# A change to a kernel

A Trainium2 kernel in Tile for eight cores. Each change is traced through the code before it is run; then its result is given, and at the end why.

## The inputs

From the reference program:

~~~python
D_MODEL = 1024
BATCH = 1
SEQ = 256
DEPTH = 2
HEAD_DIM = 64
ATTN_SCALE = HEAD_DIM ** -0.5
SWA_HEADS = D_MODEL // 128
SWA_KV_HEADS = SWA_HEADS // 4
SWA_GROUP = SWA_HEADS // SWA_KV_HEADS
SWA_WINDOW = 128
SWA_BLOCK = 128
SC_WIDTH = D_MODEL // 2
SC_KSIZE = 3
MOBA_HEADS = D_MODEL // 128
MOBA_BLOCK = 256
MOBA_TOPK = 3
MOBA_QCHUNK = 32
N_ALIBI_HEADS = SWA_HEADS + MOBA_HEADS
FFN_HIDDEN = -(-8 * D_MODEL // (3 * 256)) * 256
ALPHA = (2 * DEPTH) ** 0.25
BETA = (8 * DEPTH) ** -0.25
LN_EPS = 1e-5
A_Q = SWA_HEADS * HEAD_DIM
A_KV = SWA_KV_HEADS * HEAD_DIM
C_QKV = MOBA_HEADS * HEAD_DIM
PROJ_SIZES = (A_Q, A_KV, A_KV,
              SC_WIDTH, SC_WIDTH, SC_WIDTH,
              C_QKV, C_QKV, C_QKV,
              D_MODEL, D_MODEL, D_MODEL)
PROJ_SPLITS = tuple(int(s) for s in np.cumsum(PROJ_SIZES)[:-1])
PROJ_WIDTH = int(sum(PROJ_SIZES))
kernel_name = 'hybrid_swa_shortconv_moba_deepnorm'
_drawn_inputs = setup_float32
def setup_float32(seed: int = 0) -> dict:
    key = jax.random.key(0)
    ks = jax.random.split(key, 16)
    f32 = jnp.float32
    nrm = lambda k, shape, s: jax.random.normal(k, shape, f32) * s
    L = DEPTH
    br_in = SWA_HEADS * HEAD_DIM
    return {
        'x': jax.random.normal(ks[0], (BATCH, SEQ, D_MODEL), f32),
        'w_in': nrm(ks[1], (L, D_MODEL, PROJ_WIDTH), D_MODEL ** -0.5),
        'attn_sinks': nrm(ks[2], (L, SWA_HEADS), 0.5),
        'conv_w': nrm(ks[3], (L, SC_KSIZE, SC_WIDTH), SC_KSIZE ** -0.5),
        'w_branch_a': nrm(ks[4], (L, br_in, D_MODEL), br_in ** -0.5 * BETA),
        'w_branch_b': nrm(ks[5], (L, SC_WIDTH, D_MODEL), SC_WIDTH ** -0.5 * BETA),
        'w_branch_c': nrm(ks[6], (L, MOBA_HEADS * HEAD_DIM, D_MODEL), (MOBA_HEADS * HEAD_DIM) ** -0.5 * BETA),
        'w_out': nrm(ks[7], (L, D_MODEL, D_MODEL), D_MODEL ** -0.5 * BETA),
        'ln1_g': 1.0 + nrm(ks[8], (L, D_MODEL), 0.02),
        'ln1_b': nrm(ks[9], (L, D_MODEL), 0.02),
        'w_ffn_gate': nrm(ks[10], (L, D_MODEL, FFN_HIDDEN), D_MODEL ** -0.5 * BETA),
        'w_ffn_up': nrm(ks[11], (L, D_MODEL, FFN_HIDDEN), D_MODEL ** -0.5 * BETA),
        'w_ffn_down': nrm(ks[12], (L, FFN_HIDDEN, D_MODEL), FFN_HIDDEN ** -0.5 * BETA),
        'ln2_g': 1.0 + nrm(ks[13], (L, D_MODEL), 0.02),
        'ln2_b': nrm(ks[14], (L, D_MODEL), 0.02),
    }
def setup_float32(seed=0):
    import zlib
    import numpy as np
    out = dict(_drawn_inputs(seed))
    spreads = {}
    factors = {'attn_sinks': 8.0}
    for name, (base, spread) in spreads.items():
        noise = np.random.default_rng([zlib.crc32(name.encode()), seed]).standard_normal(out[name].shape)
        drawn = base * np.exp(spread * noise) if base else spread * noise
        out[name] = jnp.asarray(drawn.astype(out[name].dtype))
    for name, factor in factors.items():
        out[name] = (out[name] * factor).astype(out[name].dtype)
    return out
def setup_inputs():
    return {k: jnp.asarray(v).astype(jnp.bfloat16) for k, v in setup_float32(0).items()}
~~~

## The kernel

This version passes the check below. Parts that the changes do not touch are left out, as marked.

~~~python
from contextlib import ExitStack
import numpy as np
import concourse.bass as bass
from concourse import mybir
BF = mybir.dt.bfloat16
F32 = mybir.dt.float32
A = mybir.AluOpType
AF = mybir.ActivationFunctionType
AX = mybir.AxisListType
GROUPS = [list(range(8))]
ALPHA = 4.0 ** 0.25
EPS = 1e-5
# ... lines 13 to 28 left out
def hs(t):
    return slice(t * 128, (t + 1) * 128)
class K:
    def __init__(self, tc, ins, outs, st):
        self.tc, self.nc, self.ins, self.out = tc, tc.nc, ins, outs[0]
# ... lines 34 to 37 left out
        self.recv = []
        self.sent = 0
    def w(self, shape, dt=BF, name="w"):
        self.n += 1
        return self.wp.tile(list(shape), dt, name=f"{name}_{self.n}")
    def ps(self, shape, dt=F32):
        return self.pp.tile(list(shape), dt, name="ps", tag="ps", bufs=8)
# ... lines 45 to 53 stand in the diff
            d = {}
# ... lines 55 to 64 stand in the diff
        i, ap = [(k, a) for k, (t, a) in enumerate(self.recv) if t is dst][0]
        s = self.cc.sems[i]
        d = ap.rearrange("p j a f -> p j (a f)") if len(ap.shape) == 4 else ap
        inc = self.cc.remote_dma_broadcast_einops(d, src, remote_sem=s, repeat=pat, sizes=sizes)
        self.cc.wait_inc(s, inc, acquire=[ap])
    def feat(self, dst, src, j):
        self.send(dst, src, "R (q j) f -> S (R q) j f", q=16, j=j)
    def dma(self, out, in_, after=None):
        r = self.nc.sync.dma_start(out=out, in_=in_)
        if after is not None:
            self.tc.add_manual_dep(
                r.ins, after.ins.name,
                mybir.DependencyInfo(mybir.DependencyClass.Sync, mybir.DependencyReason.DATA), reason="pace",
            )
        return r
    def warm(self, n):
        p = self.ps([128, 512])
        for i in range(n):
            self.nc.tensor.matmul(p[:], self.wz[:, 0:128], self.wz[:], start=True, stop=True)
    def load_x(self):
        nc, ins = self.nc, self.ins
        self.x = self.w([128, 2, 1024], BF, "x")
        for t in range(2):
            self.dma(self.x[:, t, :], ins["x"][0, hs(t), :])
# ... lines 89 to 101 stand in the diff
        nc.gpsimd.dma_start(out=self.sk[:], in_=ins["attn_sinks"][:, :].rearrange("l o -> o l").to_broadcast([128, 2]))
        self.cwb = self.w([64, 2, 3], BF, "cwb")
        nc.gpsimd.dma_start(out=self.cwb[:], in_=ins["conv_w"].rearrange("l k c -> c l k"))
    def wslice(self, l, off, n):
        return self.ins["w_in"][l].rearrange("(p j) c -> p j c", j=8)[:, :, bass.ds(off, n)]
    def load_wa(self, l, after=()):
        pid, kv = self.pid, self.kv
        wa = self.tmp([128, 8, 3, 128], BF, "wa", bufs=1)
        it = iter(list(after) + [None] * 6)
        for i in range(3):
            src = pid * 64 if i == 0 else kv * 64 + (512 + 128 * (i - 1))
            self.dma(wa[:, :, i, 0:64], self.wslice(l, src, 64), next(it))
            self.dma(wa[:, :, i, 64:128], self.wslice(l, pid * 64 + (2304 + 512 * i), 64), next(it))
        return wa
    def load_wc(self, l, after=()):
        wc = self.tmp([128, 8, 192], BF, "wc", bufs=1)
        it = iter(list(after) + [None] * 3)
        for i in range(3):
            self.dma(wc[:, :, i * 64 : i * 64 + 64], self.wslice(l, self.pid * 64 + (768 + 512 * i), 64), next(it))
        return wc
    def load_wg(self, l, after=()):
        wg = self.tmp([128, 8, 3, 128], BF, "wg", bufs=1)
        it = iter(list(after) + [None] * 3)
        for i, c in enumerate((1, 0, 2)):
            self.dma(wg[:, :, i, :], self.wslice(l, self.pid * 128 + (3840 + 1024 * c), 128), next(it))
        return wg
    def load_br(self, l, after=()):
        ins = self.ins
        br = {}
        it = iter(list(after) + [None] * 4)
        for c in "bac":
            br[c] = self.tmp([128, 4, 128], BF, "br" + c, bufs=1)
            self.dma(br[c][:], ins["w_branch_" + c][l].rearrange("(p j) c -> p j c", j=4), next(it))
        wo = self.tmp([128, 8, 128], BF, "wo", bufs=1)
        self.dma(wo[:], ins["w_out"][l].rearrange("(p j) c -> p j c", j=8), next(it))
        return br, wo
    def load_gu(self, l, after=()):
        gu = self.tmp([128, 8, 704], BF, "gu", bufs=1)
        it = iter(list(after) + [None] * 4)
        for j in (0, 4):
            for i, nm in enumerate(("w_ffn_gate", "w_ffn_up")):
                src = self.ins[nm][l].rearrange("(p j) c -> p j c", j=8)
                self.dma(gu[:, j : j + 4, i * 352 : (i + 1) * 352], src[:, j : j + 4, :], next(it))
        return gu
    def load_dn(self, l, after=()):
        dn = self.tmp([128, 22, 128], BF, "dn", bufs=1)
        src = self.ins["w_ffn_down"][l].rearrange("(r i) c -> r i c", r=8)
        it = iter(list(after) + [None] * 8)
        for r in range(8):
            d = dn[16 * r : 16 * r + 16, :, :]
            self.dma(d[:, 0:16, :].rearrange("q (m j) c -> q m (j c)", m=2),
                     src[r, 0:256, :].rearrange("(m q j) c -> q m (j c)", m=2, q=16), next(it))
            self.dma(d[:, 16:22, :].rearrange("q j c -> q (j c)"),
# ... lines 155 to 166 stand in the diff
    def setup_early(self):
        nc = self.nc
        self.wz = self.w([128, 512], BF, "wz")
        nc.vector.memset(self.wz[:], 0.0)
        self.warm(9)
        self.idf = self.w([128, 128], F32, "idf")
        self.idb = self.w([128, 128], BF, "idb")
        nc.gpsimd.memset(self.idf[:], 0.0)
        nc.gpsimd.affine_select(out=self.idf[:], in_=self.idf[:], compare_op=A.not_equal, fill=1.0,
                                base=0, pattern=[[-1, 128]], channel_multiplier=1)
        nc.vector.tensor_copy(self.idb[:], self.idf[:])
        self.ones = self.w([128, 1], BF, "ones")
# ... lines 179 to 197 stand in the diff
        nc.gpsimd.iota(d[:, 0:128], pattern=[[-1, 128]], base=0, channel_multiplier=1, allow_small_or_imprecise_dtypes=True)
        nc.gpsimd.iota(d[:, 128:384], pattern=[[-1, 256]], base=128, channel_multiplier=1, allow_small_or_imprecise_dtypes=True)
# ... lines 200 to 205 left out
        return d
    def setup_bias2(self):
# ... lines 208 to 217 stand in the diff
        for l in range(2):
            self.L.append([self.w([128, 2, 128 * (t + 1) + 1], F32, "L") for t in range(2)])
            for t in range(2):
                n = 128 * (t + 1)
                nc.vector.tensor_copy(self.L[l][t][:, 0, n : n + 1], self.sk[:, l : l + 1])
                nc.vector.memset(self.L[l][t][:, 1, n : n + 1], -FAR)
        self.cw = self.w([64, 2, 3], F32, "cw")
        nc.vector.tensor_copy(self.cw[:], self.cwb[:])
    def setup_ln(self):
        nc = self.nc
        self.g = self.w([128, 4, 2], F32, "g")
        nc.vector.tensor_copy(self.g[:], self.ownb[:])
        self.hg = self.w([128, 4, 2], F32, "hg")
        nc.vector.tensor_scalar(self.hg[:], self.ownb[:], 0.5, None, op0=A.mult)
        self.ag = self.w([128, 4, 2], F32, "ag")
# ... lines 233 to 255 stand in the diff
        nc = self.nc
        xT = [self.w([128, 8, 128], name="xT") for _ in range(2)]
        for t in range(2):
            ps = self.ps([128, 8, 128], BF)
            v = self.x[:, t, :].rearrange("q (p j) -> q j p", j=8)
            for j in range(8):
                nc.tensor.transpose(ps[:, j, :], v[:, j, :], self.idb[:])
            nc.vector.tensor_copy(xT[t][:, 0:4, :], ps[:, 0:4, :])
            nc.scalar.copy(xT[t][:, 4:8, :], ps[:, 4:8, :])
        return xT
    def resid0(self):
        nc = self.nc
        ps = self.ps([128, 2, 128], BF)
        for t in range(2):
            nc.tensor.transpose(ps[:, t, :], self.xo[:, t, :], self.idb[:])
        res = [self.w([128, 128], F32, "res") for _ in range(2)]
        rg = [self.w([128, 128], F32, "rg") for _ in range(2)]
        for t in range(2):
# ... lines 274 to 298 stand in the diff
        tot = self.tmp([128, 2 * k], F32, "tot", bufs=4)
        nc.vector.tensor_reduce(tot[:], SS[:].rearrange("p r f -> p f r"), axis=AX.X, op=A.add)
        v = self.tmp([128, k], F32, "v", bufs=4)
        for t in range(k):
            nc.vector.scalar_tensor_tensor(v[:, t : t + 1], tot[:, t : t + 1], tot[:, t : t + 1], tot[:, k + t : k + t + 1],
                                           op0=A.mult, op1=A.subtract, reverse1=True)
# ... lines 305 to 335 stand in the diff
            nc.scalar.activation(rg[:], res[:], AF.Copy, scale=self.gcol(self.g, n + 1))
        return res, rg
    def zstage_a(self, n, ps, res, rg, Z):
        nc = self.nc
        zg = self.tmp([128, 128], BF, "zg", bufs=4)
        r = nc.vector.scalar_tensor_tensor(zg[:], ps[:], self.gcol(self.hg, n), rg[:], op0=A.mult, op1=A.add)
        self.feat(Z, zg[:], 8)
        zb = self.tmp([128, 2, 128], BF, "zb", bufs=2)
        nc.vector.scalar_tensor_tensor(zb[:, 0, :], ps[:], 0.5, res[:], op0=A.mult, op1=A.add)
        nc.scalar.activation(zb[:, 1, :], zb[:, 0, :], AF.Square)
        return (ps, res, zb), r
    def zstage_b(self, zs, S):
        nc = self.nc
        st = self.ps([128, 2, 2])
        for i in range(2):
# ... lines 351 to 417 stand in the diff
            nc.vector.tensor_tensor_reduce(out=L[:, h, 0:n], in0=s[:, h, :], in1=self.bias[t][:, h, :], scale=0.125,
                                           scalar=-3e38, op0=A.add, op1=A.max, accum_out=mx[:, h : h + 1])
        nm = self.tmp([128, 2], F32, "nm")
        nc.vector.scalar_tensor_tensor(nm[:], mx[:], -1.0, self.nsink[:, l, :], op0=A.mult, op1=A.min)
        P = self.tmp([128, 2, n + 1], BF, f"P{t}", bufs=1)
        sm = self.tmp([128, 2], F32, "sm")
        for h in range(2):
            nc.scalar.activation(P[:, h, :], L[:, h, :], AF.Exp, bias=nm[:, h : h + 1], accum_out=sm[:, h : h + 1])
        return P, sm
    def norm(self, sm):
        nc = self.nc
        rv = self.tmp([128, 2], F32, "rv")
        nc.vector.reciprocal(rv[:], sm[:])
        dg = self.tmp([128, 2, 128], BF, "dg")
        for h in range(2):
            nc.vector.tensor_scalar(dg[:, h, :], self.idb[:], rv[:, h : h + 1], None, op0=A.mult)
        return dg
    def pv_a(self, t, P, dg):
# ... lines 436 to 450 left out
    def pv_b(self, t, pt, Y):
# ... lines 452 to 455 left out
        for h in range(2):
            for k in range(t + 1):
                nc.tensor.matmul(y[:, h, :], self.vt[k][:, h * 64 : h * 64 + 128], pt[:, h, k, :], start=i == 0, stop=i == last)
                i += 1
        ys = self.tmp([64, 2, 128], BF, "ys", bufs=2)
# ... lines 461 to 510 stand in the diff
        return gt
    def br_ac(self, br, gt, Y):
        nc = self.nc
        p = self.ps([128, 2, 128])
        for i, c in enumerate("ac"):
            for j in range(4):
                nc.tensor.matmul(p[:, i, :], br[c][:, j, :], Y[:, j, i, :], start=i == 0 and j == 0, stop=i == 1 and j == 3)
        s = self.tmp([128, 2, 128], F32, "sac")
        nc.vector.scalar_tensor_tensor(s[:], gt[:, 1:3, :], 1.0, p[:], op0=A.add, op1=A.mult)
        nc.vector.tensor_tensor(s[:, 0, :], s[:, 0, :], s[:, 1, :], op=A.add)
        return s
    def br_b(self, t, br, gt, Y, s, M):
        nc = self.nc
        p = self.ps([128, 128])
        for j in range(4):
            nc.tensor.matmul(p[:], br["b"][:, j, :], Y[:, j, hs(t)], start=j == 0, stop=j == 3)
        mb = self.tmp([128, 128], F32, "mb")
        nc.vector.scalar_tensor_tensor(mb[:], gt[:, 0, :], 1.0, p[:], op0=A.add, op1=A.mult)
        m = self.tmp([128, 128], BF, "m")
        r = nc.vector.tensor_tensor(m[:], s[:, 0, :], mb[:], op=A.add)
        self.feat(M, m[:], 8)
        return r
    def wout(self, wo, M):
# ... lines 534 to 553 stand in the diff
        t, q = tq
        i0, i1 = PIECES[m]
        M = 16 * (i1 - i0)
        h = self.tmp([128, 128], BF, "h", bufs=6)
        r = nc.vector.scalar_tensor_tensor(h[:M, :], t[:M, :], 1.0, q[:M, :], op0=A.add, op1=A.mult)
        self.feat(H, h[:M, :], i1 - i0)
# ... lines 560 to 567 left out
    def down_tok(self, dn, H):
        nc = self.nc
        p = self.ps([128, 128])
        for (i0, i1), h in zip(PIECES, H):
# ... lines 572 to 690 stand in the diff
        res = [self.ln_res(2 * l, z32[0], ln0), self.ln_res(2 * l, z32[1], ln1)]
        return res, ev
    def final(self, dn, res):
        nc = self.nc
        R = self.R[1]
        rp = self.ps([128, 2, 128])
        for t in range(2):
            nc.tensor.transpose(rp[:, t, :], res[t][0][:], self.idf[:])
# ... lines 699 to 702 left out
        for i, nm in enumerate(("ln2_g", "ln2_b")):
            self.dma(gbc[:, i, :], self.ins[nm][1:2, :].to_broadcast([128, 1024]))
        zs = []
# ... lines 706 to 717 left out
        lns = [None, None]
# ... lines 719 to 723 left out
                nc.vector.tensor_scalar(o[:, s], zf[:, s], lns[t]["mean"][:, 0:1], lns[t]["rs"][:], op0=A.subtract, op1=A.mult)
# ... lines 725 to 729 left out
        lns[0] = self.ln_a(R["s2"][0], 1)
# ... lines 731 to 735 left out
        lns[1] = self.ln_a(R["s2"][1], 1)
        part(0, 1, 2)
        for c in range(2):
            for k in range(3):
# ... lines 740 to 787 stand in the diff
        k = K(tc, ins, outs, st)
        k.alloc_recv()
        k.cc = st.enter_context(
            tc.collective(replica_groups=GROUPS, shared_outs=[a for _, a in k.recv], sems=len(k.recv))
# ... lines 792 to 794 left out
~~~

## The check

Each version is built for the chip and then run in the instruction-level simulator with its race detector on. The run must end, and the outputs must be finite and agree with the reference within bounds. A version can fail by a data race, a semaphore race, a deadlock, NaN or inf, wrong values, a read of memory that it has not written, or a refusal by the build. The simulator fills memory that was never written with NaN and refuses most reads of bytes that still belong to an earlier tile. Tile gives a tile its slot at its first write; tiles of one tag take their slots in the order in which the code first writes them, while other ready work may be reordered; a deadlock over slots is found when the kernel is built.

## Change 1, to the kernel above

~~~diff
--- before.py
+++ after.py
@@ -45,9 +45,9 @@
     def tmp(self, shape, dt, tag, bufs=2):
         return self.tp.tile(list(shape), dt, name=tag, tag=tag, bufs=bufs)
     def alloc_recv(self):
-        def r(shape, dt=BF, extra=0):
-            t = self.w(shape[:-1] + [shape[-1] + extra], dt, "rcv")
-            self.recv.append((t, t[:, :, 0 : shape[-1]] if extra else t[:]))
+        def r(shape, dt=BF):
+            t = self.w(shape, dt, "rcv")
+            self.recv.append((t, t[:]))
             return t
         self.R = []
         for l in range(2):
@@ -55,10 +55,10 @@
             d["yb"] = r([128, 4, 256])
             d["yac"] = [r([128, 4, 2, 128]) for _ in range(2)]
             d["m"] = [r([128, 8, 128]) for _ in range(2)]
-            d["z"] = [r([128, 8, 128], extra=2 * (1 - t)) for t in range(2)]
+            d["z"] = [r([128, 8, 128]) for _ in range(2)]
             d["s"] = r([128, 8, 4], F32)
             d["h"] = [[r([128, i1 - i0, 128]) for i0, i1 in PIECES] for _ in range(2)]
-            d["z2"] = [r([128, 8, 128], extra=2 * (1 - t) * (1 - l)) for t in range(2)]
+            d["z2"] = [r([128, 8, 128]) for _ in range(2)]
             d["s2"] = r([128, 8, 4], F32) if l == 0 else [r([128, 8, 2], F32) for _ in range(2)]
             self.R.append(d)
     def send(self, dst, src, pat, **sizes):
@@ -89,13 +89,14 @@
         self.pid = nc.sync.partition_id()
         self.kv = self.pid // 4
     def load_slopes(self):
-        nc, pid = self.nc, self.pid
+        nc = self.nc
+        pid = nc.scalar.partition_id()
         tab = np.zeros((8, 2), np.float32)
         for r in range(8):
             tab[r] = [-8.0 * 2.0 ** (-8.0 * (r + 1) / 16), -8.0 * 2.0 ** (-8.0 * (r + 9) / 16)]
         tab = nc.inline_tensor(tab, name="slopes")
         self.slope = self.w([128, 2], F32, "slope")
-        self.dma(self.slope[:], tab[bass.ds(pid, 1), :].to_broadcast([128, 2]))
+        nc.scalar.dma_start(out=self.slope[:], in_=tab[bass.ds(pid, 1), :].to_broadcast([128, 2]))
     def load_small_pool(self):
         nc, ins = self.nc, self.ins
         self.sk = self.w([128, 2], BF, "sk")
@@ -155,12 +156,13 @@
                      src[r, 256:352, :].rearrange("(q j) c -> q (j c)", q=16))
         return dn
     def load_ln(self):
-        ins, pid = self.ins, self.pid
+        nc, ins = self.nc, self.ins
+        pid = nc.gpsimd.partition_id()
         self.lnb = self.w([128, 4, 2, 8], BF, "lnb")
         self.ownb = self.w([128, 4, 2], BF, "ownb")
         for i, nm in enumerate(("ln1_g", "ln1_b", "ln2_g", "ln2_b")):
-            self.dma(self.ownb[:, i, :], ins[nm][:, bass.ds(pid * 128, 128)].rearrange("l c -> c l"))
-            self.dma(self.lnb[:, i, :, :], ins[nm].rearrange("l (p j) -> p l j", j=8))
+            nc.gpsimd.dma_start(out=self.ownb[:, i, :], in_=ins[nm][:, bass.ds(pid * 128, 128)].rearrange("l c -> c l"))
+            nc.gpsimd.dma_start(out=self.lnb[:, i, :, :], in_=ins[nm].rearrange("l (p j) -> p l j", j=8))
     def load_xo(self):
         self.xo = self.w([128, 2, 128], BF, "xo")
         self.dma(self.xo[:], self.ins["x"][0].rearrange("(t p) c -> p t c", p=128)[:, :, bass.ds(self.pid * 128, 128)])
@@ -179,19 +181,13 @@
         nc.vector.memset(self.ones[:], 1.0)
         self.mh = self.w([128, 2], F32, "mh")
         nc.vector.memset(self.mh[:], -0.5)
-        self.qa, self.qc = self.w([128, 256], BF, "qa"), self.w([128, 256], BF, "qc")
         self.vt = [self.w([128, 192], BF, "vt") for _ in range(2)]
-        self.X = self.w([128, 2, 128], BF, "X")
+        self.X = self.w([128, 2, 2], BF, "X")
         self.u = self.w([64, 258], F32, "u")
-        for t in (self.qa[:], self.qc[:], self.X[:], self.vt[0][:, 128:192], self.vt[1][:, 128:192],
-                  self.u[:, 0:2]):
+        for t in (self.vt[0][:, 128:192], self.vt[1][:, 128:192], self.u[:, 0:2]):
             nc.vector.memset(t, 0.0)
-        self.town = self.w([128, 3, 128], BF, "town")
-        self.gb = self.w([128, 8, 128], BF, "gb")
-        self.T = {k: self.w([128, n, 128], BF, "T" + k) for k, n in
-                  (("qk", 2), ("c", 2), ("g", 3), ("f0", 2), ("f1", 2), ("f2", 2))}
-        for t in (self.town, self.gb, *self.T.values()):
-            nc.vector.memset(t[:], 0.0)
+        self.town = self.w([128, 3, 2], BF, "town")
+        self.gb = self.w([128, 3, 8, 2], BF, "gb")
     def setup_bias(self):
         nc = self.nc
         d = self.w([128, 640], F32, "dist")
@@ -208,10 +204,11 @@
         nc, d = self.nc, self.dist
         self.bias = [self.w([128, 2, 128 * (t + 1)], F32, "bias") for t in range(2)]
         s = self.slope
-        nc.vector.tensor_scalar(self.bias[0][:, 0, :], d[:, 0:128], s[:, 0:1], None, op0=A.mult)
-        nc.vector.tensor_scalar(self.bias[0][:, 1, :], d[:, 0:128], s[:, 1:2], None, op0=A.mult)
-        nc.vector.tensor_scalar(self.bias[1][:, 0, :], d[:, 384:640], s[:, 0:1], None, op0=A.mult)
-        nc.vector.tensor_scalar(self.bias[1][:, 1, :], d[:, 128:384], s[:, 1:2], None, op0=A.mult)
+        for o, i, k in ((self.bias[0][:, 0, :], d[:, 0:128], 0), (self.bias[0][:, 1, :], d[:, 0:128], 1),
+                        (self.bias[1][:, 0, :], d[:, 384:640], 0), (self.bias[1][:, 1, :], d[:, 128:384], 1)):
+            nc.gpsimd.tensor_scalar(o, i, s[:, k : k + 1], None, op0=A.mult)
+    def setup_sinks(self):
+        nc = self.nc
         self.L, self.nsink = [], self.w([128, 2, 2], F32, "nsink")
         nc.vector.memset(self.nsink[:], 3e38)
         nc.vector.tensor_scalar(self.nsink[:, :, 0], self.sk[:], -1.0, None, op0=A.mult)
@@ -233,23 +230,20 @@
         nc.vector.tensor_scalar(self.ag[:], self.ownb[:], ALPHA, None, op0=A.mult)
     def setup_ln2(self):
         nc = self.nc
-        town, R = self.town, self.R
         for n in range(3):
             i, l = 2 * (n % 2), n // 2
-            nc.vector.tensor_copy(town[:, n, 0:1], self.ag[:, i, l : l + 1])
-            nc.vector.tensor_copy(town[:, n, 32:33], self.ag[:, i + 1, l : l + 1])
-            z = (R[0]["z"], R[0]["z2"], R[1]["z"])[n][0]
             for k in range(2):
-                nc.gpsimd.tensor_copy(z[:, :, 128 + k], self.lnb[:, i + k, l, :])
-        nc.gpsimd.tensor_copy(self.gb[:, :, 0], self.lnb[:, 2, 0, :])
-        nc.gpsimd.tensor_copy(self.gb[:, :, 32], self.lnb[:, 3, 0, :])
+                nc.gpsimd.tensor_copy(self.gb[:, n, :, k], self.lnb[:, i + k, l, :])
+        for n in range(3):
+            i, l = 2 * (n % 2), n // 2
+            nc.gpsimd.tensor_copy(self.town[:, n, :], self.ag[:, i : i + 2, l])
     def setup_ln3(self):
         nc = self.nc
         ps = self.ps([128, 3, 128], BF)
         for n in range(3):
-            nc.tensor.transpose(ps[:, n, :], self.town[:, n, :], self.idb[:])
-        self.rown = self.w([128, 3, 128], BF, "rown")
-        nc.scalar.copy(self.rown[:], ps[:])
+            nc.tensor.transpose(ps[:2, n, :], self.town[:, n, :], self.idb[:])
+        self.rown = self.w([2, 3, 128], BF, "rown")
+        nc.scalar.copy(self.rown[:], ps[:2])
     def gcol(self, tab, n):
         return tab[:, 2 * (n % 2), n // 2 : n // 2 + 1]
     def transpose_x(self):
@@ -274,25 +268,18 @@
             nc.vector.tensor_scalar(res[t][:], ps[:, t, :], ALPHA, None, op0=A.mult)
             nc.vector.tensor_scalar(rg[t][:], ps[:, t, :], self.gcol(self.ag, 0), None, op0=A.mult)
         return res, rg
-    def cols(self, key, c, M=128):
-        self.nc.vector.tensor_copy(self.T[key][:M, :, 0:33:32], c[:M])
-    def rows(self, key):
-        nc = self.nc
-        T = self.T[key]
-        k = T.shape[1]
-        ps = self.ps([128, k, 128], BF)
-        for i in range(k):
-            nc.tensor.transpose(ps[:, i, :], T[:, i, :], self.idb[:])
-        sc = self.tmp([128, k, 128], BF, "sc" + key, bufs=1)
-        nc.scalar.copy(sc[:], ps[:])
-        return sc
-    def rows_v(self, wa):
-        nc = self.nc
-        ps = self.ps([128, 128])
-        for j in range(8):
-            nc.tensor.matmul(ps[:], self.gb[:, j, :], wa[:, j, 2, :], start=j == 0, stop=j == 7)
-        sc = self.tmp([128, 128], BF, "scv", bufs=1)
-        nc.scalar.copy(sc[:], ps[:])
+    def rows(self, n, key, ws):
+        nc = self.nc
+        tot = sum(w.shape[-1] for w in ws)
+        sc = self.tmp([2, tot], BF, "sc" + key, bufs=1)
+        o = 0
+        for w in ws:
+            N = w.shape[-1]
+            ps = self.ps([128, 512])
+            for j in range(8):
+                nc.tensor.matmul(ps[:2, 0:N], self.gb[:, n, j, :], w[:, j, :], start=j == 0, stop=j == 7)
+            nc.scalar.copy(sc[:, o : o + N], ps[:2, 0:N])
+            o += N
         return sc
     def ln_a(self, SS, k):
         nc = self.nc
@@ -305,31 +292,31 @@
         nc.vector.tensor_scalar(v[:], v[:], 0.0, EPS, op0=A.max, op1=A.add)
         rs = self.tmp([128, k], F32, "rs", bufs=4)
         nc.gpsimd.tensor_tensor(rs[:], v[:], self.mh[:, 0:k], op=A.pow)
+        if k == 2:
+            nc.vector.tensor_scalar(self.X[:, :, 0], tot[:, 0:2], -1.0, None, op0=A.mult)
         return {"v": v, "rs": rs, "mean": tot}
     def ln_x(self, d):
         nc = self.nc
-        nc.vector.tensor_scalar(self.X[:, :, 0], d["mean"][:, 0:2], -1.0, None, op0=A.mult)
-        nc.vector.tensor_tensor(self.X[:, :, 32], d["v"][:], d["rs"][:], op=A.mult)
+        nc.vector.tensor_tensor(self.X[:, :, 1], d["v"][:], d["rs"][:], op=A.mult)
     def ln_b(self, d):
         nc = self.nc
-        ps = self.ps([128, 2, 2, 128])
-        for t in range(2):
-            nc.tensor.matmul(ps[:, 0, t, :], d["rs"][:, t : t + 1].to_broadcast([128, 128]), self.idf[:], start=t == 0, stop=False)
-        for t in range(2):
-            nc.tensor.matmul(ps[:, 1, t, :], self.X[:, t, :], self.idb[:], start=False, stop=t == 1)
+        ps = [self.ps([128, 2, 128]) for _ in range(2)]
         rb = self.tmp([128, 2, 128], F32, "rb", bufs=2)
-        nc.scalar.copy(rb[:], ps[:, 0])
-        r2 = self.tmp([128, 2, 128], BF, "r2", bufs=2)
-        nc.vector.tensor_copy(r2[:], ps[:, 1])
-        return [{"rb2": rb[:], "rb": rb[:, t, :], "r2": r2[:, t, :], "rs": d["rs"][:, t : t + 1]} for t in range(2)]
+        r2 = self.tmp([2, 2, 128], BF, "r2", bufs=2)
+        for t in range(2):
+            nc.tensor.matmul(ps[t][:, 0, :], d["rs"][:, t : t + 1].to_broadcast([128, 128]), self.idf[:], start=True, stop=False)
+            nc.tensor.matmul(ps[t][:2, 1, :], self.X[:, t, :], self.idb[:], start=False, stop=True)
+            nc.vector.tensor_copy(r2[:, t, :], ps[t][:2, 1, :])
+            nc.scalar.copy(rb[:, t, :], ps[t][:, 0, :])
+        return [{"rb2": rb[:].rearrange("p a b -> p (a b)"), "rb": rb[:, t, :], "r2": r2[:, t, :], "rs": d["rs"][:, t : t + 1]} for t in range(2)]
     def ln_res(self, n, z32, d):
         nc = self.nc
         pc = self.ps([128, 128])
-        nc.tensor.matmul(pc[:], self.rown[:, n, :], d["r2"][:], start=True, stop=True)
+        nc.tensor.matmul(pc[:], self.rown[:, n, :], d["r2"], start=True, stop=True)
         t = self.tmp([128, 128], F32, "lr")
         nc.vector.scalar_tensor_tensor(t[:], z32[:], self.gcol(self.ag, n), pc[:], op0=A.mult, op1=A.add)
         res = self.w([128, 128], F32, "res")
-        nc.vector.tensor_tensor(res[:], t[:], d["rb"][:], op=A.mult)
+        nc.vector.tensor_tensor(res[:], t[:], d["rb"], op=A.mult)
         rg = None
         if n < 2:
             rg = self.w([128, 128], F32, "rg")
@@ -351,67 +338,55 @@
             for t in range(2):
                 nc.tensor.matmul(st[:, i, t : t + 1], zs[t][2][:, i, :], self.ones[:], start=i + t == 0, stop=i + t == 2)
         ss = self.tmp([128, 4], F32, "ss", bufs=2)
-        nc.scalar.activation(ss[:], st[:].rearrange("p a b -> p (a b)"), AF.Copy, scale=1.0 / 1024)
+        r = nc.scalar.activation(ss[:], st[:].rearrange("p a b -> p (a b)"), AF.Copy, scale=1.0 / 1024)
         self.send(S, ss[:], "R p f -> S p R f")
+        return r
     def zstage_c(self, zs):
         ps, res, _ = zs
         z32 = self.w([128, 128], F32, "z32")
         self.nc.vector.scalar_tensor_tensor(z32[:], ps[:], 0.5, res[:], op0=A.mult, op1=A.add)
         return z32
-    def mm8(self, ps, wf, z, start, stop, pc=None, cstart=False, cstop=False):
+    def mm8(self, ps, wf, z, start, stop):
         r = None
         for j in range(8):
-            q = self.nc.tensor.matmul(ps, wf(j), z[:, j, 0:128], start=start and j == 0, stop=stop and j == 7)
+            q = self.nc.tensor.matmul(ps, wf(j), z[:, j, :], start=start and j == 0, stop=stop and j == 7)
             r = r or q
-            if pc is not None:
-                self.nc.tensor.matmul(pc, wf(j), z[:, j, 128:130], start=cstart and j == 0, stop=cstop and j == 7)
         return r
-    def group(self, z, wfs, ln, x, M=128, warm=0):
+    def group(self, z, wfs, ln, M=128, warm=0):
         k = len(wfs)
         p = self.ps([128, k, 128])
-        c = self.ps([128, k, 2]) if x else None
         first = None
         for i, wf in enumerate(wfs):
-            f = self.mm8(p[:M, i, :], wf, z, i == 0, i == k - 1 and not ln,
-                         c[:M, i, :] if x else None, i == 0, i == k - 1)
+            f = self.mm8(p[:M, i, :], wf, z, i == 0, i == k - 1 and not ln)
             first = first or f
             if warm:
                 self.warm(warm)
-        if x:
-            self.cols(x, c, M)
         return p, first
-    def qkv_mm(self, z, W, ln, x=None, warm=0):
-        nc = self.nc
+    def qk_mm(self, z, W, ln, warm=0):
         wa = W["wa"]
-        qk, first = self.group(z, [lambda j, i=i: wa[:, j, i, :] for i in range(2)], ln, x, warm=warm)
+        return self.group(z, [lambda j, i=i: wa[:, j, i, :] for i in range(2)], ln, warm=warm)
+    def v_mm(self, z, W, ln):
         v = self.ps([128, 128])
         for j in range(8):
-            nc.tensor.matmul(v[:], z[:, j, 0:128], wa[:, j, 2, :], start=j == 0, stop=j == 7 and not ln)
-        return (qk, v), first
-    def qkv_ev(self, p, rows, ln, t):
-        nc = self.nc
-        qk, v = p
-        if ln:
-            rqk, rv = rows
-            for i in range(2):
-                nc.tensor.matmul(qk[:, i, 0:128], rqk[:, i, :], ln["r2"][:], start=False, stop=i == 1)
-            nc.tensor.matmul(v[:], ln["r2"][:], rv[:], start=False, stop=True)
-            rb = ln["rb"]
-            nc.vector.tensor_tensor(self.qa[0:64, hs(t)], qk[0:64, 0, 0:128], rb[0:64, :], op=A.mult)
-            nc.vector.tensor_tensor(self.kk[:, hs(t)], qk[:, 1, 0:128], rb[:], op=A.mult)
-            nc.vector.tensor_tensor(self.qc[64:128, hs(t)], qk[64:128, 0, 0:128], rb[64:128, :], op=A.mult)
-            nc.scalar.activation(self.vt[t][:, 0:128], v[:], AF.Copy, scale=ln["rs"][:])
-        else:
-            nc.vector.tensor_copy(self.qa[0:64, hs(t)], qk[0:64, 0, :])
-            nc.scalar.copy(self.kk[:, hs(t)], qk[:, 1, :])
-            nc.vector.tensor_copy(self.qc[64:128, hs(t)], qk[64:128, 0, :])
-            nc.scalar.copy(self.vt[t][:, 0:128], v[:])
+            self.nc.tensor.matmul(v[:], z[:, j, :], W["wa"][:, j, 2, :], start=j == 0, stop=j == 7 and not ln)
+        return v
+    def qkv_ev(self, qk, v, rows, ln, t):
+        nc = self.nc
+        for i in range(2):
+            nc.tensor.matmul(qk[:, i, :], rows[:, i * 128 : i * 128 + 128], ln["r2"], start=False, stop=i == 1)
+        nc.tensor.matmul(v[:], ln["r2"], rows[:, 256:384], start=False, stop=True)
+        nc.vector.tensor_tensor(self.QK[:, :, hs(t)], qk[:], ln["rb"].unsqueeze(1).to_broadcast([128, 2, 128]), op=A.mult)
+        nc.scalar.activation(self.vt[t][:, 0:128], v[:], AF.Copy, scale=ln["rs"])
+    def qk_ev0(self, qk, t):
+        self.nc.vector.tensor_copy(self.QK[:, 0, hs(t)], qk[:, 0, :])
+        self.nc.scalar.copy(self.QK[:, 1, hs(t)], qk[:, 1, :])
     def scores(self, l, t):
         nc = self.nc
         n = 128 * (t + 1)
         s = self.ps([128, 2, n])
-        for h, q in enumerate((self.qa, self.qc)):
-            nc.tensor.matmul(s[:, h, :], q[:, hs(t)], self.kk[:, 0:n], start=h == 0, stop=h == 1)
+        for h in range(2):
+            pr = slice(h * 64, h * 64 + 64)
+            nc.tensor.matmul(s[:, h, :], self.QK[pr, 0, hs(t)], self.QK[pr, 1, 0:n], start=h == 0, stop=h == 1)
         L = self.L[l][t]
         mx = self.tmp([128, 2], F32, "mx")
         for h in range(2):
@@ -461,50 +436,53 @@
         r = nc.scalar.copy(ys[:], y[0:64, :, :])
         self.feat(Y, ys[:].rearrange("p a f -> p (a f)"), 4)
         return r
-    def conv_mm(self, z, W, p, t, ln, x=None):
+    def conv_mm(self, z, W, p, t, ln):
         wc = W["wc"]
-        c = self.ps([128, 2, 2]) if x else None
         for i in range(2):
             self.mm8(p[:, i, t, :], lambda j: wc[:, j, i * 64 : i * 64 + 128], z, t == 0 and i == 0,
-                     t == 1 and i == 1 and not ln, c[:, i, :] if x else None, i == 0, i == 1)
-        if x:
-            self.cols(x, c)
+                     t == 1 and i == 1 and not ln)
     def conv_corr(self, p, rows, lns):
         for i in range(2):
             for t in range(2):
-                self.nc.tensor.matmul(p[:, i, t, :], rows[:, i, :], lns[t]["r2"][:], start=False, stop=i + t == 2)
-    def conv_out(self, l, p, rb, Y):
-        nc, u, cw = self.nc, self.u, self.cw
+                self.nc.tensor.matmul(p[:, i, t, :], rows[:, i * 64 : i * 64 + 128], lns[t]["r2"], start=False, stop=i + t == 2)
+    def conv_in(self, p, rb):
+        nc = self.nc
         hb = self.tmp([128, 256], F32, "hb", bufs=1)
+        cc_ = None
         if rb is not None:
             nc.vector.tensor_tensor(hb[:], p[:, 0], rb, op=A.mult)
             cc_ = self.tmp([128, 256], F32, "cc", bufs=1)
             nc.vector.tensor_tensor(cc_[64:128, :], p[64:128, 1], rb[64:128], op=A.mult)
-            nc.vector.tensor_tensor(u[:, 2:258], cc_[64:128, :], hb[0:64, :], op=A.mult)
         else:
-            nc.scalar.copy(hb[:], p[:, 0])
-            nc.vector.tensor_tensor(u[:, 2:258], p[64:128, 1], hb[0:64, :], op=A.mult)
+            nc.scalar.copy(hb[:], p[:, 0].rearrange("p a b -> p (a b)"))
+        return hb, cc_
+    def conv_u(self, p, hb, cc_):
+        src = cc_[64:128, :] if cc_ is not None else p[64:128, 1].rearrange("p a b -> p (a b)")
+        self.nc.vector.tensor_tensor(self.u[:, 2:258], src, hb[0:64, :], op=A.mult)
+    def conv_cv(self, l):
+        nc, u, cw = self.nc, self.u, self.cw
         cv = self.tmp([64, 256], F32, "cv", bufs=1)
         nc.vector.tensor_scalar(cv[:], u[:, 0:256], cw[:, l, 0:1], None, op0=A.mult)
+        return cv
+    def conv_out(self, l, hb, cv, Y):
+        nc, u, cw = self.nc, self.u, self.cw
         nc.vector.scalar_tensor_tensor(cv[:], u[:, 1:257], cw[:, l, 1:2], cv[:], op0=A.mult, op1=A.add)
         nc.vector.scalar_tensor_tensor(cv[:], u[:, 2:258], cw[:, l, 2:3], cv[:], op0=A.mult, op1=A.add)
         yb = self.tmp([64, 256], BF, "yb", bufs=1)
         r = nc.vector.tensor_tensor(yb[:], hb[64:128, :], cv[:], op=A.mult)
         self.feat(Y, yb[:], 4)
         return r
-    def corr(self, p, rows, ln, M=128):
-        k = p.shape[1]
-        for i in range(k):
-            self.nc.tensor.matmul(p[:M, i, 0:128], rows[:, i, 0:M], ln["r2"][:], start=False, stop=i == k - 1)
-    def gates_mm(self, z, W, ln, x=None):
-        wg = W["wg"]
-        return self.group(z, [lambda j, i=i: wg[:, j, i, :] for i in range(3)], ln, x)[0]
+    def corr(self, p, rows, offs, ln, M=128):
+        for i, o in enumerate(offs):
+            self.nc.tensor.matmul(p[:M, i, :], rows[:, o : o + M], ln["r2"], start=False, stop=i == len(offs) - 1)
+    def gate_mm(self, i, g, z, W, ln):
+        self.mm8(g[:, i, :], lambda j: W["wg"][:, j, i, :], z, i == 0, i == 2 and not ln)
     def gates_ev(self, p, ln):
         nc = self.nc
         gt = self.tmp([128, 3, 128], F32, "gt", bufs=2)
         if ln:
             gg = self.tmp([128, 3, 128], F32, "gg", bufs=2)
-            nc.vector.tensor_tensor(gg[:], p[:, :, 0:128], ln["rb"][:].unsqueeze(1).to_broadcast([128, 3, 128]), op=A.mult)
+            nc.vector.tensor_tensor(gg[:], p[:], ln["rb"].unsqueeze(1).to_broadcast([128, 3, 128]), op=A.mult)
             nc.scalar.activation(gt[:], gg[:], AF.Tanh, scale=0.5)
         else:
             nc.scalar.activation(gt[:], p[:], AF.Tanh, scale=0.5)
@@ -534,20 +512,20 @@
         p = self.ps([128, 128])
         first = self.mm8(p[:], lambda j: wo[:, j, :], M, True, True)
         return p, first
-    def up_mm(self, z, gu, m, x=None):
+    def up_mm(self, z, gu, m):
         i0, i1 = PIECES[m]
         c0, c1 = 16 * i0, 16 * i1
-        return self.group(z, [lambda j, o=o: gu[:, j, o + c0 : o + c1] for o in (0, 352)], True, x, M=c1 - c0)
+        return self.group(z, [lambda j, o=o: gu[:, j, o + c0 : o + c1] for o in (0, 352)], True, M=c1 - c0)
     def up_g(self, p, ln, m):
         nc = self.nc
         i0, i1 = PIECES[m]
         M = 16 * (i1 - i0)
         g = self.tmp([128, 2, 128], F32, "fgu", bufs=3)
-        nc.vector.tensor_tensor(g[:M], p[:M, :, 0:128], ln["rb"][:M, :].unsqueeze(1).to_broadcast([M, 2, 128]), op=A.mult)
+        nc.vector.tensor_tensor(g[:M], p[:M], ln["rb"][:M, :].unsqueeze(1).to_broadcast([M, 2, 128]), op=A.mult)
         t = self.tmp([128, 128], F32, "ft", bufs=3)
         nc.scalar.activation(t[:M, :], g[:M, 0, :], AF.Tanh, scale=0.5)
         q = self.tmp([128, 128], F32, "fq", bufs=3)
-        nc.vector.tensor_tensor(q[:M, :], g[:M, 0, :], g[:M, 1, :], op=A.mult)
+        nc.gpsimd.tensor_tensor(q[:M, :], g[:M, 0, :], g[:M, 1, :], op=A.mult)
         return t, q
     def up_h(self, tq, m, H):
         nc = self.nc
@@ -572,119 +550,136 @@
             for i in range(i0, i1):
                 nc.tensor.matmul(p[:], h[:, i - i0, :], dn[:, i, :], start=i == 0, stop=i == 21)
         return p
-    def mixer(self, l, Z, W, br, wo, S=None, lnres=None, hook=None):
+    def mixer(self, l, Z, W, br, wo, S=None, lnres=None, hook=None, rows=None, gu=None):
+        nc = self.nc
         R = self.R[l]
         lns = [None, None]
-        self.kk = self.tmp([128, 256], BF, "kk", bufs=2)
+        self.QK = self.tmp([128, 2, 256], BF, "QK", bufs=2)
         ev = {}
+        c = self.ps([128, 2, 2, 128])
         if S is not None:
-            rv = self.rows_v(W["wa"])
-            p0, ev["q0"] = self.qkv_mm(Z[0], W, True, x="qk")
-            c = self.ps([128, 2, 2, 128])
-            self.conv_mm(Z[0], W, c, 0, True, x="c")
             a = self.ln_a(S, 2)
-            rqk = self.rows("qk")
-            rc = self.rows("c")
+            p0, ev["q0"] = self.qk_mm(Z[0], W, True)
+            v0 = self.v_mm(Z[0], W, True)
+            self.conv_mm(Z[0], W, c, 0, True)
+            p1, ev["q1"] = self.qk_mm(Z[1], W, True)
+            v1 = self.v_mm(Z[1], W, True)
+            self.conv_mm(Z[1], W, c, 1, True)
             self.ln_x(a)
-            p1, ev["q1"] = self.qkv_mm(Z[1], W, True)
             lns = self.ln_b(a)
-            self.conv_mm(Z[1], W, c, 1, True)
-            self.qkv_ev(p0, (rqk, rv), lns[0], 0)
-            self.qkv_ev(p1, (rqk, rv), lns[1], 1)
-            self.conv_corr(c, rc, lns)
+            self.qkv_ev(p0, v0, rows["qkv"], lns[0], 0)
+            self.qkv_ev(p1, v1, rows["qkv"], lns[1], 1)
+            P0, s0 = self.scores(l, 0)
+            self.conv_corr(c, rows["c"], lns)
+            P1, s1 = self.scores(l, 1)
+            g = [self.ps([128, 3, 128]) for _ in range(2)]
+            for i in range(3):
+                self.gate_mm(i, g[0], Z[0], W, True)
+            hb, cc_ = self.conv_in(c, lns[0]["rb2"])
+            dg0 = self.norm(s0)
+            pt0 = self.pv_a(0, P0, dg0)
+            self.conv_u(c, hb, cc_)
+            self.gate_mm(0, g[1], Z[1], W, True)
+            ev["y0"] = self.pv_b(0, pt0, R["yac"][0])
+            dg1 = self.norm(s1)
+            self.gate_mm(1, g[1], Z[1], W, True)
+            cv = self.conv_cv(l)
+            pt1 = self.pv_a(1, P1, dg1)
+            self.gate_mm(2, g[1], Z[1], W, True)
+            ev["y1"] = self.pv_b(1, pt1, R["yac"][1])
+            ev["yb"] = self.conv_out(l, hb, cv, R["yb"])
+            rg_ = self.rows(1, "g", [W["wg"][:].rearrange("p j i c -> p j (i c)")])
+            for t in range(2):
+                self.corr(g[t], rg_, (0, 128, 256), lns[t])
+            hook(ev)
+            gt = [self.gates_ev(g[t], lns[t]) for t in range(2)]
+        else:
+            p0, ev["q0"] = self.qk_mm(Z[0], W, False, warm=3)
+            self.qk_ev0(p0, 0)
+            p1, ev["q1"] = self.qk_mm(Z[1], W, False)
+            self.qk_ev0(p1, 1)
             P0, s0 = self.scores(l, 0)
             P1, s1 = self.scores(l, 1)
-            g0 = self.gates_mm(Z[0], W, True, x="g")
+            for t in range(2):
+                v = self.v_mm(Z[t], W, False)
+                nc.vector.tensor_copy(self.vt[t][:, 0:128], v[:])
             dg0 = self.norm(s0)
             pt0 = self.pv_a(0, P0, dg0)
+            self.conv_mm(Z[0], W, c, 0, None)
             ev["y0"] = self.pv_b(0, pt0, R["yac"][0])
             dg1 = self.norm(s1)
+            self.conv_mm(Z[1], W, c, 1, None)
+            hb, cc_ = self.conv_in(c, None)
+            self.conv_u(c, hb, cc_)
             pt1 = self.pv_a(1, P1, dg1)
+            g = [self.ps([128, 3, 128]) for _ in range(2)]
+            self.gate_mm(0, g[0], Z[0], W, False)
+            cv = self.conv_cv(l)
             ev["y1"] = self.pv_b(1, pt1, R["yac"][1])
-            rb = lns[0]["rb2"]
-            ev["yb"] = self.conv_out(l, c, rb, R["yb"])
-            rg_ = self.rows("g")
-            g1 = self.gates_mm(Z[1], W, True)
-            self.corr(g0, rg_, lns[0])
-            self.corr(g1, rg_, lns[1])
+            ev["yb"] = self.conv_out(l, hb, cv, R["yb"])
+            self.gate_mm(0, g[1], Z[1], W, False)
+            for i in range(1, 3):
+                for t in range(2):
+                    self.gate_mm(i, g[t], Z[t], W, False)
             hook(ev)
-            gt = [self.gates_ev(g0, lns[0]), self.gates_ev(g1, lns[1])]
+            gt = [self.gates_ev(g[t], None) for t in range(2)]
+        self.warm(3)
+        sac = [self.br_ac(br, gt[t], R["yac"][t]) for t in range(2)]
+        for t in range(2):
+            ev[f"m{t}"] = self.br_b(t, br, gt[t], R["yb"], sac[t], R["m"][t])
+        if S is not None:
             rr = [lnres(t, lns[t]) for t in range(2)]
             res, rg = [a for a, _ in rr], [b for _, b in rr]
         else:
-            p0, ev["q0"] = self.qkv_mm(Z[0], W, False, warm=3)
-            self.qkv_ev(p0, None, None, 0)
-            p1, ev["q1"] = self.qkv_mm(Z[1], W, False)
-            self.setup_bias2()
-            self.qkv_ev(p1, None, None, 1)
-            P0, s0 = self.scores(l, 0)
-            P1, s1 = self.scores(l, 1)
-            c = self.ps([128, 2, 2, 128])
-            for t in range(2):
-                self.conv_mm(Z[t], W, c, t, None)
-            dg0 = self.norm(s0)
-            pt0 = self.pv_a(0, P0, dg0)
-            ev["y0"] = self.pv_b(0, pt0, R["yac"][0])
-            self.warm(2)
-            dg1 = self.norm(s1)
-            pt1 = self.pv_a(1, P1, dg1)
-            self.warm(1)
-            ev["y1"] = self.pv_b(1, pt1, R["yac"][1])
-            g0 = self.gates_mm(Z[0], W, False)
-            ev["yb"] = self.conv_out(l, c, None, R["yb"])
-            g1 = self.gates_mm(Z[1], W, False)
-            hook(ev)
-            gt = [self.gates_ev(g0, None), self.gates_ev(g1, None)]
             res, rg = self.resid0()
-        self.warm(3)
-        sac = [self.br_ac(br, gt[t], R["yac"][t]) for t in range(2)]
-        for t in range(2):
-            ev[f"m{t}"] = self.br_b(t, br, gt[t], R["yb"], sac[t], R["m"][t])
-        if not S:
+        if S is None:
             self.setup_ln3()
-        self.warm(4)
+        fr = None
+        if l:
+            fr = self.rows(2, "f", [gu()[:, :, 0:352], gu()[:, :, 352:704]])
+        else:
+            self.warm(4)
         zs = []
         for t in range(2):
             p, ev[f"w{t}"] = self.wout(wo, R["m"][t])
             z, ev[f"z{t}"] = self.zstage_a(2 * l, p, res[t], rg[t], R["z"][t])
             zs.append(z)
         self.zstage_b(zs, R["s"])
-        self.warm(2)
-        return [self.zstage_c(z) for z in zs], ev
-    def ffn_up(self, l, gu, z32, hook=None):
+        if not l:
+            fr = self.rows(0, "f", [gu()[:, :, 0:352], gu()[:, :, 352:704]])
+        else:
+            self.warm(2)
+        return [self.zstage_c(z) for z in zs], ev, fr
+    def ffn_up(self, l, gu, z32, fr):
         R = self.R[l]
         Z, S, H = R["z"], R["s"], R["h"]
         ev, res = {}, []
         p, q = [None] * 3, [None] * 3
-        r = [None] * 3
-        p[0], ev["u0"] = self.up_mm(Z[0], gu, 0, x="f0")
-        p[1], _ = self.up_mm(Z[0], gu, 1, x="f1")
         a = self.ln_a(S, 2)
-        r[0] = self.rows("f0")
-        p[2], _ = self.up_mm(Z[0], gu, 2, x="f2")
+        p[0], ev["u0"] = self.up_mm(Z[0], gu, 0)
+        p[1], _ = self.up_mm(Z[0], gu, 1)
+        p[2], _ = self.up_mm(Z[0], gu, 2)
         self.ln_x(a)
-        r[1] = self.rows("f1")
         lns = self.ln_b(a)
         ln0, ln1 = lns
+        self.corr(p[0], fr, (0, 352), ln0)
+        self.corr(p[1], fr, (128, 480), ln0)
+        self.corr(p[2], fr, (256, 608), ln0, 96)
         q[0], ev["u1"] = self.up_mm(Z[1], gu, 0)
-        r[2] = self.rows("f2")
-        self.corr(p[0], r[0], ln0)
-        self.corr(p[1], r[1], ln0)
-        self.corr(p[2], r[2], ln0, 96)
-        self.corr(q[0], r[0], ln1)
+        self.corr(q[0], fr, (0, 352), ln1)
         x0 = self.up_g(p[0], ln0, 0)
         x1 = self.up_g(p[1], ln0, 1)
         ev["h00"] = self.up_h(x0, 0, H[0][0])
         x2 = self.up_g(p[2], ln0, 2)
         ev["h01"] = self.up_h(x1, 1, H[0][1])
         q[1], _ = self.up_mm(Z[1], gu, 1)
-        self.corr(q[1], r[1], ln1)
+        self.corr(q[1], fr, (128, 480), ln1)
         x0 = self.up_g(q[0], ln1, 0)
         ev["h02"] = self.up_h(x2, 2, H[0][2])
         x1 = self.up_g(q[1], ln1, 1)
         ev["h10"] = self.up_h(x0, 0, H[1][0])
         q[2], _ = self.up_mm(Z[1], gu, 2)
-        self.corr(q[2], r[2], ln1, 96)
+        self.corr(q[2], fr, (256, 608), ln1, 96)
         x2 = self.up_g(q[2], ln1, 2)
         ev["h11"] = self.up_h(x1, 1, H[1][1])
         ev["h12"] = self.up_h(x2, 2, H[1][2])
@@ -740,48 +735,50 @@
                 part(1, c, k)
     def run(self):
         R = self.R
+        self.load_slopes()
         self.load_x()
         self.load_small_pool()
         self.setup_early()
         self.dist = self.setup_bias()
+        self.setup_bias2()
+        self.load_ln()
+        self.setup_sinks()
         W0, W1, st = {}, {}, {}
         W0["wa"] = self.load_wa(0)
-        self.load_slopes()
         W0["wc"] = self.load_wc(0)
         W0["wg"] = self.load_wg(0)
+        br0, wo0 = self.load_br(0)
         self.load_xo()
-        br0, wo0 = self.load_br(0)
-        self.load_ln()
         xT = self.transpose_x()
         def hook0(ev):
-            st["gu"] = self.load_gu(0, [ev["y0"], ev["y1"], ev["yb"], None])
+            st["gu"] = self.load_gu(0, [ev["y1"], ev["yb"]])
             st["dn"] = self.load_dn(0)
             self.setup_ln()
             self.setup_ln2()
-        z32, ev = self.mixer(0, xT, W0, br0, wo0, hook=hook0)
+        z32, ev, fr = self.mixer(0, xT, W0, br0, wo0, hook=hook0, gu=lambda: st["gu"])
         gu0, dn0 = st["gu"], st["dn"]
-        res, ev = self.ffn_up(0, gu0, z32)
-        W1["wa"] = self.load_wa(1, [ev["u0"], None, ev["h00"], ev["h01"], ev["h02"], ev["h10"]])
-        W1["wc"] = self.load_wc(1, [ev["h11"], ev["h12"]])
+        res, ev = self.ffn_up(0, gu0, z32, fr)
+        W1["wa"] = self.load_wa(1, [ev["u0"]])
+        W1["wc"] = self.load_wc(1)
         zs = []
-        self.warm(3)
+        rows = {"qkv": self.rows(1, "qkv", [W1["wa"][:].rearrange("p j i c -> p j (i c)")])}
         for t in range(2):
             p = self.down(dn0, R[0]["h"][t])
             z, ev[f"z{t}"] = self.zstage_a(1, p, res[t][0], res[t][1], R[0]["z2"][t])
             zs.append(z)
             if t == 0:
-                self.warm(4)
-        self.zstage_b(zs, R[0]["s2"])
+                rows["c"] = self.rows(1, "c", [W1["wc"][:]])
+        e = self.zstage_b(zs, R[0]["s2"])
         z2 = [self.zstage_c(z) for z in zs]
-        W1["wg"] = self.load_wg(1, [ev["z0"], ev["z1"]])
+        W1["wg"] = self.load_wg(1, [e])
         br1, wo1 = self.load_br(1)
         def hook1(ev):
-            st["gu"] = self.load_gu(1, [ev["q1"], ev["y0"], ev["y1"], ev["yb"]])
+            st["gu"] = self.load_gu(1)
             st["dn"] = self.load_dn(1)
-        z32, ev = self.mixer(1, R[0]["z2"], W1, br1, wo1, S=R[0]["s2"],
-                             lnres=lambda t, ln: self.ln_res(1, z2[t], ln), hook=hook1)
+        z32, ev, fr = self.mixer(1, R[0]["z2"], W1, br1, wo1, S=R[0]["s2"],
+                             lnres=lambda t, ln: self.ln_res(1, z2[t], ln), hook=hook1, rows=rows, gu=lambda: st["gu"])
         gu1, dn1 = st["gu"], st["dn"]
-        res, ev = self.ffn_up(1, gu1, z32)
+        res, ev = self.ffn_up(1, gu1, z32, fr)
         self.final(dn1, res)
 def kernel(tc, ins, outs):
     with ExitStack() as st:
~~~

### Trace

1. Hunks in order.
- `alloc_recv`: `z`/`z2` lose two extra columns.
- `load_slopes` moves to the scalar queue, `load_ln` to gpsimd.
- `setup_early`: `qa`, `qc`, `T` and most memsets go; `X` is [128,2,2], `town` [128,3,2], `gb` [128,3,8,2].
- `setup_bias2` moves to gpsimd and `setup_sinks` splits off. `setup_ln2/3` fill the compact tables and `rown` is [2,3,128].
- `rows` becomes a direct matmul into `ps[:2]`. `ln_a`, `ln_x`, `ln_b` and `ln_res` use K=2 rows and two banks.
- `qkv_ev`, `qk_ev0` and `scores` use one tile `QK` [128,2,256].
- Conv, gates and up helpers are split; `q` in `up_g` goes to gpsimd.
- `mixer`, `ffn_up` and `run` are reordered.

2. Receive buffers. `self.recv.append((t, t[:]))` keeps one entry per tile in the same order, so `cc.sems[i]` stays paired. Columns 128:130 were read only by the removed `z[:, j, 128:130]`; `mm8` now reads `z[:, j, :]`, 128 wide. Closed.

3. Setup order. `load_slopes` runs before `load_x` sets `self.pid`, but takes `nc.scalar.partition_id()` itself. `setup_bias2` needs `self.dist` and `self.slope`, both made earlier. `setup_sinks` needs `sk` and `cwb` from `load_small_pool`. The gpsimd `tensor_scalar` touches only SBUF. The `load_ln` DMAs neither cast nor transpose by hardware.

4. Are the unzeroed tables fully written before use? `gb[:, n, :, k]` is written for n=0..2, k=0..1: all 48 columns. `town[:, n, :]` takes two columns from `ag[:, i : i + 2, l]`, for all n. `X[:, :, 0]` comes from `ln_a` when k==2 and `X[:, :, 1]` from `ln_x`, before `ln_b`. `hook0` fills `gb` before `setup_ln3` and `rows(0, ...)`. Closed.

5. The arithmetic of `rows`. Row 0 of `ps[:2, 0:N]` is g·W, row 1 is b·W. N is 384, 192, or 352 twice, each at most 512 fp32. The index n selects ln1 of layer 0, ln2 of layer 0, ln1 of layer 1, for n=0,1,2. `r2` has rows -mean and v·rs, so the product after `rb` is rs(Wz - mean·gW) + bW, since v·rs·rs is 1. Offsets: qkv 0, 128, 256; conv 0:128 and 64:192; gates 0, 128, 256; ffn (0,352), (128,480), (256,608) with M=96, ending at 352 and 704. All lie in the row tile.

6. `ln_b` banks. The first matmul of `ps[t]` has `start=True` over 128 partitions, clearing all four quadrants. The second, `ps[t][:2, 1, :]` with `start=False`, uses disjoint columns and overwrites. Both have K=128. `r2` is read by vector and `rb` by scalar from one bank; Tile orders two engines on one bank.

7. K=2 corrections. `corr`, `conv_corr`, `qkv_ev` use partitions 0-1 of `rows` and `r2`, so row group 0. The earlier accumulation into the bank has K=128 and uses every row group, group 0 included. These overlap rather than forming two disjoint row tiles of one mode. No disjoint pair arises here.

8. Slots of `ps`, eight banks. In layer 1: `p0`, `v0`, `c`, `p1`, `v1` are 5, and two of `ln_b` make 7. `scores(l,0)` makes 8 at most, and the first five are released by evacuations needing no new slot, apart from `c`. `c` waits for `conv_u`; by then `g[0]`, two scores tiles and the pv tiles fit. In `ffn_up`: three `p`, two `ln_b`, `q[0]`: 6. The `rows(0, "f")` tiles coexist with two output tiles that `zstage_c` still reads. No cycle.

9. SBUF tags and sync queue. `wa`, `wc`, `gu`, `dn`, `wg` have bufs=1. `load_wa(1)` waits on `u0` and for layer-0 readers, all earlier. `rows["c"]` needs `wc`, queued before `load_wg(1, [e])`, whose wait needs `down(dn0)`; `dn0` is queued still earlier. `hook0` waits on `y1` and `yb`, which need only `wa` and `wc`. `scf` is rewritten only after `ffn_up(0)`. No cycle.

10. `conv_in` mixes `p[:, 0]` [128,2,128] with a flat `rb` [128,256]. The old `u` line likewise mixed `p[64:128, 1]` with flat `hb`, 256 elements each, in the built code. The counts agree.

11. `scores`. Before, `q` was a zero-padded 128-partition tile (`qa`, `qc`) against `self.kk`, so both heads contracted over 128 rows. Now `pr = slice(h * 64, h * 64 + 64)` and `nc.tensor.matmul(s[:, h, :], self.QK[pr, 0, hs(t)], self.QK[pr, 1, 0:n], start=h == 0, stop=h == 1)`. For h=0 the operands sit on partitions 0-63, row groups 0 and 1; for h=1 on 64-127, row groups 2 and 3. The values are right: head a in 0:64, head c in 64:128.

12. Do the two heads write one bank? `s` is [128,2,n] fp32. For t=0, n=128 it takes 1024 bytes; for t=1, n=256, exactly 2048 bytes. One `ps` slot is one bank either way. Both outputs cover partitions 0-127, so all four quadrants are shared, in columns 0:n and n:2n. The h=1 matmul directly follows h=0.

13. Does anything separate them? The Trainium skill's TensorE page says matmuls on distinct row groups run concurrently, starting about 4 ns apart, and finish in program order. Completion order therefore does not prevent simultaneous writes. Its PSUM page says different row tiles may not access one bank at the same time, that software must synchronise them, and that measured writes of this kind raise `PSUM_COLLISION`. Tile gives two TensorE instructions only queue order, which is enough except across row tiles. No printed line adds a wait, and disjoint columns do not help.

14. Could the flags repair it? h=0 clears the bits and h=1 overwrites its columns; this concerns accumulation, not simultaneous access. The conflict stands for both layers and both t, first in layer 0 at `scores(l, 0)`.

15. `up_g` on gpsimd reads `g` from SBUF and writes SBUF `q`. `vt[:, 128:192]` and `u[:, 0:2]` are still zeroed. No fault there.

16. Weighing. The padding's removal leaves two adjacent matmuls on disjoint row tiles sharing one bank in every quadrant, on every schedule that issues them back to back. The forecast is a PSUM bank conflict reported at the first `scores`. The residual doubt is whether the check models concurrency of row tiles.

Verdict before the run: it fails with a data race (chance of passing: 36 in 100).

### Result

The version failed with a data race.

~~~text
concourse.bass_interp.WorkerRaceCondition: Worker process crashed during simulation: 1 (exit code 1), 2 (exit code 1), 3 (exit code 1), 4 (exit code 1), 5 (exit code 1), 6 (exit code 1), 7 (exit code 1), 8 (exit code 1)
Worker 1 raised bass_rust.PsumBankConflict: PSUM bank conflict (core 0): PE WRITE(ps_332) and the earlier PE WRITE(ps_332) both use PSUM bank 4, partitions 0-31, and nothing orders them: the earlier instruction is PE instruction #128 and engine PE is only synchronized with PE instructions through #88. PSUM collision: two Tensor Engine matmuls from different row tiles (stationary operands at SBUF partitions 0 and 64, tiling mode 64x128) write the same PSUM bank quadrant (partitions 0-127 and 0-127) without ordering. The PE array runs different row tiles of one tiling mode concurrently; on trn2  [cut]
Prior Instruction I-333 :  PE Matmult wait:S[Activation_88]>=3 out=[dt.float32@ps_332_set:[[256, 128], [1, 128]]] in=[dt.bfloat16@QK_284_set+256:[[512, 64], [1, 128]], dt.bfloat16@QK_284_set:[[512, 64], [1, 128]]] start_tensor_calc=True stop_tensor_calc=False tile_size=(64, 128) tile_position=(0, 0) ldweights=False  layer=timed_kernel
Current Instruction I-334 :  PE Matmult out=[dt.float32@ps_332_set+128:[[256, 128], [1, 128]]] in=[dt.bfloat16@QK_284_set+33024:[[512, 64], [1, 128]], dt.bfloat16@QK_284_set+32768:[[512, 64], [1, 128]]] start_tensor_calc=False stop_tensor_calc=True tile_size=(64, 128) tile_position=(64, 0) ldweights=False  update:S[PE_88]+=2 layer=timed_kernel
Prior Instruction Traceback:
File "kernel.py", line 791, in kernel
k.run()
File "kernel.py", line 758, in run
z32, ev, fr = self.mixer(0, xT, W0, br0, wo0, hook=hook0, gu=lambda: st["gu"])
File "kernel.py", line 601, in mixer
P0, s0 = self.scores(l, 0)
~~~

## Why change 1 failed

Another version passed the same check. Against the failing version:

~~~diff
--- before.py
+++ after.py
@@ -182,9 +182,9 @@
         self.mh = self.w([128, 2], F32, "mh")
         nc.vector.memset(self.mh[:], -0.5)
         self.vt = [self.w([128, 192], BF, "vt") for _ in range(2)]
-        self.X = self.w([128, 2, 2], BF, "X")
+        self.X = self.w([128, 2, 128], BF, "X")
         self.u = self.w([64, 258], F32, "u")
-        for t in (self.vt[0][:, 128:192], self.vt[1][:, 128:192], self.u[:, 0:2]):
+        for t in (self.X[:], self.vt[0][:, 128:192], self.vt[1][:, 128:192], self.u[:, 0:2]):
             nc.vector.memset(t, 0.0)
         self.town = self.w([128, 3, 2], BF, "town")
         self.gb = self.w([128, 3, 8, 2], BF, "gb")
@@ -305,7 +305,7 @@
         r2 = self.tmp([2, 2, 128], BF, "r2", bufs=2)
         for t in range(2):
             nc.tensor.matmul(ps[t][:, 0, :], d["rs"][:, t : t + 1].to_broadcast([128, 128]), self.idf[:], start=True, stop=False)
-            nc.tensor.matmul(ps[t][:2, 1, :], self.X[:, t, :], self.idb[:], start=False, stop=True)
+            nc.tensor.matmul(ps[t][:, 1, :], self.X[:, t, :], self.idb[:], start=False, stop=True)
             nc.vector.tensor_copy(r2[:, t, :], ps[t][:2, 1, :])
             nc.scalar.copy(rb[:, t, :], ps[t][:, 0, :])
         return [{"rb2": rb[:].rearrange("p a b -> p (a b)"), "rb": rb[:, t, :], "r2": r2[:, t, :], "rs": d["rs"][:, t : t + 1]} for t in range(2)]
@@ -383,14 +383,14 @@
     def scores(self, l, t):
         nc = self.nc
         n = 128 * (t + 1)
-        s = self.ps([128, 2, n])
+        s = [self.ps([128, n]) for _ in range(2)]
         for h in range(2):
             pr = slice(h * 64, h * 64 + 64)
-            nc.tensor.matmul(s[:, h, :], self.QK[pr, 0, hs(t)], self.QK[pr, 1, 0:n], start=h == 0, stop=h == 1)
+            nc.tensor.matmul(s[h][:], self.QK[pr, 0, hs(t)], self.QK[pr, 1, 0:n], start=True, stop=True)
         L = self.L[l][t]
         mx = self.tmp([128, 2], F32, "mx")
         for h in range(2):
-            nc.vector.tensor_tensor_reduce(out=L[:, h, 0:n], in0=s[:, h, :], in1=self.bias[t][:, h, :], scale=0.125,
+            nc.vector.tensor_tensor_reduce(out=L[:, h, 0:n], in0=s[h][:], in1=self.bias[t][:, h, :], scale=0.125,
                                            scalar=-3e38, op0=A.add, op1=A.max, accum_out=mx[:, h : h + 1])
         nm = self.tmp([128, 2], F32, "nm")
         nc.vector.scalar_tensor_tensor(nm[:], mx[:], -1.0, self.nsink[:, l, :], op0=A.mult, op1=A.min)
~~~

The fault is in `scores`. `pr = slice(h * 64, h * 64 + 64)` gives head 0 operands on SBUF partitions 0-63 and head 1 operands on 64-127. Both matmuls write one tile, `s = self.ps([128, 2, n])`. At `scores(l, 0)` this is 2 × 128 × 4 = 1024 bytes per partition, inside one 2 KiB bank. I-333 writes columns 0-127 at tile position (0, 0). I-334 writes columns 128-255 at (64, 0). Both cover partitions 0-127, hence all four quadrants, and I-334 carries no wait. The message says PE is synchronized with PE only through #88, while the earlier write is #128.

The deciding rule is in the PSUM page and repeated in the message: matmuls of different row tiles of one tiling mode may not write one bank quadrant without ordering. Queue order is not enough.

The passing kernel contracted over all 128 partitions with zero-padded `qa` and `qc` against `kk`, so both matmuls used the whole array height.

The repair, `s = [self.ps([128, n]) for _ in range(2)]`, with `start=True, stop=True` on each, gives each head its own bank. That is a cure. The diff also zero-pads `X` and widens the second matmul of `ln_b` to 128 output partitions. `ln_b` first runs in `ffn_up(0)`, after the failing `scores`, so those lines have no part in this fault, and the two runs do not show whether they were needed. A chip would be harmed too: the PSUM page records error 1004 for such writes at 4 or more fp32 columns, and these have 128.

The trace in hindsight. The forecast was right, by the right cause; steps 11 to 13 decided it. Step 1 is false in saying that the up helpers are split: `up_mm` only loses its `x` argument, and `up_g` only simplifies an operand and moves `q` to gpsimd. Step 8 is false in "`c` waits for `conv_u`" for layer 1: there `conv_in` copies the second half into `cc_`, so `conv_u` reads SBUF and `conv_in` is the last PSUM reader. Step 9 is false in "which need only `wa` and `wc`": `y1` and `yb` also need `x`, and `y1` needs the slopes and sinks and `yb` the `cwb` load; these are all issued earlier, so its conclusion stands. The result settles the doubt in step 16: the checker models concurrent row tiles. The conflict at t=1 and in layer 1 was not run, since the simulation stopped at the first `scores`.

To carry over. When zero-padded full-height operands are replaced by partition slices, check whether adjacent matmuls now form different row tiles. If they do, in one tiling mode, check that they do not write the same PSUM bank and quadrant without ordering, since disjoint columns and queue order do not protect them.
